# Transformer block: four sequence mixers, then a squared-ReLU MLP, with residuals

A Trainium2 kernel in Tile, and a series of changes to it. Each change is traced through the code, then its result is given.

The sequence is processed in two halves of `TH` = 512 positions. Inputs multiplied by the `g_pre` gain are split into high and low F32R parts, projected on TensorE, and run through RWKV, HGRN, attention and LRU mixers whose results go to `mixd` in DRAM. `out_mm` multiplies them by `wout`, collects sums of squares in `ss` and evacuates PSUM into `yo` tiles; `residual` applies the inverse RMS, the `gpost` gain and the residual input, and stores to `x1d`. `part2` runs the squared-ReLU MLP with block sums and differences in place of a plain blocked product, passing intermediates through `hx` and `tx`. Tile generates the semaphores from the accesses to each tile, and the tags with fixed `bufs` bound how many tiles live at once.

## The inputs

The reference program's inputs, by name, type and shape:

~~~text
x: float32 [1, 1024, 1024]
norm_mix_pre: float32 [1, 1024]
norm_mix_post: float32 [1, 1024]
norm_mlp_pre: float32 [1, 1024]
norm_mlp_post: float32 [1, 1024]
w_in: float32 [1, 1024, 3200]
w_out: float32 [1, 1024, 1024]
attn_rel_bias: float32 [1, 4, 513]
hgrn_lb_logits: float32 [1, 256]
hgrn_norm: float32 [1, 256]
rwkv_mu: float32 [1, 896]
rwkv_w0: float32 [1, 256]
rwkv_w2: float32 [1, 32, 256]
rwkv_a0: float32 [1, 256]
rwkv_a2: float32 [1, 32, 256]
rwkv_g2: float32 [1, 64, 256]
rwkv_k_k: float32 [1, 256]
rwkv_k_a: float32 [1, 256]
rwkv_r_k: float32 [1, 4, 64]
rwkv_ln_w: float32 [1, 256]
rwkv_ln_b: float32 [1, 256]
lru_conv_w: float32 [1, 4, 256]
lru_conv_b: float32 [1, 256]
lru_wa: float32 [1, 4, 64, 64]
lru_ba: float32 [1, 256]
lru_wx: float32 [1, 4, 64, 64]
lru_bx: float32 [1, 256]
lru_lambda: float32 [1, 256]
mlp_w1: float32 [1, 1024, 4096]
mlp_w2: float32 [1, 4096, 1024]
~~~

## The kernel

This version passes the check below. Parts that the changes do not touch are left out, as marked.

~~~python
import math
from contextlib import ExitStack
import concourse.bass as bass
import concourse.tile as tile
from concourse import mybir
from concourse._compat import with_exitstack
F32 = mybir.dt.float32
F32R = mybir.dt.float32r
BF16 = mybir.dt.bfloat16
I32 = mybir.dt.int32
AF = mybir.ActivationFunctionType
ALU = mybir.AluOpType
AX = mybir.AxisListType
MULT, ADD, SUB, MAX, MIN = ALU.mult, ALU.add, ALU.subtract, ALU.max, ALU.min
PSUM = bass.MemoryType.PSUM
DRAM = bass.MemoryType.DRAM
P = 128
D = 1024
SEQ = 1024
TH = 512
NK = 8
NHID = 32
NA, NB, NC, ND = 16, 11, 6, 3
NHI, NLO = 8, 9
PB = {"fm": 2, "pa": 2, "py": 1, "ph": 1}
CH = 64
RMS_EPS = 1e-6
GN_EPS = 64 * 1e-5
GELU_C = math.sqrt(2.0 / math.pi)
DECAY_C = math.exp(-0.5)
PRIO_UP = 200
NFILL = 4
NWR, NHL, NHO, NS1, NHL2, NHL3, NHO2, NR2, NXR, NJ = 4, 6, 2, 6, 12, 2, 6, 8, 4, 2
KORD = ((0, 1, 2, 3, 4, 5, 6, 7), (4, 5, 6, 7, 2, 3, 0, 1))
PO0 = (("fm", "fm", "pa", "pa"), ("fm", "fm", "pa", "pa"))
PO1 = (("fm", "fm", "pa", "pa"), ("py", "fm", "pa", "ph"))
NQ = NHID // 4
NTAIL = 2
ORDER = ("RALH", "RHAL")
PRIO = {"p1": 130, "R1": 200, "Rs00": 535, "Ah30": 730, "Rs11": 30, "Hq0": 400, "Ah11": 400, "At1": 400,
# ... lines 41 to 44 left out
LEVELS = (32, 16, 8, 4, 2, 1)
VEC = {}
# ... lines 47 to 51 left out
NVEC = _n
W_LO, W_K, W_R, W_V = 2560, 2048, 1792, 2304
H_Q, H_F, H_I, H_G = 768, 1024, 1280, 1536
A_Q, A_K, A_V = 0, 256, 512
L_X, L_G = 2688, 2944
def win_groups():
    fm = [W_LO, W_K, W_K + P, W_R, W_R + P, W_V, W_V + P, H_F, H_F + P, H_Q, H_Q + P]
    out = [(c, P) for c in fm]
    out += [(H_I, 256), (H_G, 256)]
    out += [(c, P) for c in (A_K, A_K + P, A_Q, A_Q + P)]
    out += [(A_V, 256)]
    out += [(c, P) for c in (L_X, L_X + P, L_G, L_G + P)]
    return out
@with_exitstack
def body(ctx: ExitStack, tc: tile.TileContext, A: dict, out: bass.AP, dbg=None, stop_after=None):
    nc = tc.nc
    V, S, G, T = nc.vector, nc.scalar, nc.gpsimd, nc.tensor
    const = ctx.enter_context(tc.tile_pool(name="const", bufs=1))
    dram = ctx.enter_context(tc.tile_pool(name="dram", bufs=1, space=DRAM))
    small = ctx.enter_context(tc.tile_pool(name="small", bufs=2))
    uid = [0]
    sec = ExitStack()
    def at(*key):
        sec.close()
        n = PRIO.get("".join(map(str, key)), 0)
        if n:
            sec.enter_context(tc.high_priority(offset=n))
    def nm(base):
        uid[0] += 1
        return f"{base}_{uid[0]}"
    def bank(name, tag="pa"):
        return psp.tile([P, 512], F32, tag=tag, name=nm(name), bufs=PB[tag])
    def bank2(name):
        return psp.tile([P, 2, 512], F32, tag="pb", name=nm(name), bufs=1)
    def load(name, shape, pool=const):
        t = pool.tile(shape, F32, tag=name, name=name)
        nc.sync.dma_start(t[:], A[name])
        return t
    vecs = const.tile([P, NVEC], F32, tag="vecs", name="vecs")
    ident = const.tile([P, P], F32, tag="ident", name="ident")
    ones = const.tile([P, P], F32, tag="ones", name="ones")
    G.memset(ones[:], 1.0)
    bcol = const.tile([P, 4], F32, tag="bcol", name="bcol")
# ... lines 95 to 98 left out
    warm = const.tile([P, 1], F32, tag="warm", name="warm")
    S.activation(warm[:], bcol[:, 0:1], AF.Sqrt)
    B_EPS, B_LN, B_4EPS, B_GN = (bcol[:, i:i + 1] for i in range(4))
    def vec(name, i=0):
        c = VEC[name] + i
        return vecs[:, c:c + 1]
    consts = {}
    def load_consts():
# ... lines 107 to 112 left out
        lm8 = keep.tile([P, 6 * CH], mybir.dt.uint8, tag="lm8", name="lm8")
        V.tensor_copy(lm8[:], lm)
        consts["lmask"] = lm8
        om = keep.tile([P, 25], F32, tag="om", name="om")
# ... lines 117 to 122 left out
    def wraw(src):
        raw = wpool[0].tile([P, 1024], F32, tag="wr", name=nm("wr"), bufs=2)
        nc.sync.dma_start(raw[:], src)
        return raw
    def wload(src, eng=None):
        return wparts(wraw(src), eng)
    def wparts(raw, eng=None):
        wp = wpool[0]
        hi = wp.tile([P, 1024], F32R, tag="wh", name=nm("wh"))
        S.copy(hi[:], raw[:])
        lo = wp.tile([P, 1024], F32R, tag="wl", name=nm("wl"))
        (eng or G).tensor_tensor(lo[:], raw[:], hi[:].bitcast(F32), SUB)
        return hi, lo
    def split(eng_lo, hi, lo, src, scale=None):
        S.copy(hi, src)
        eng_lo.tensor_tensor(lo, src, hi.bitcast(F32), SUB)
    part1 = ctx.enter_context(ExitStack())
    wpool = [part1.enter_context(tc.tile_pool(name="wp", bufs=2))]
    psp_ = ctx.enter_context(ExitStack())
    psp = psp_.enter_context(tc.tile_pool(name="psp", bufs=1, space=PSUM))
    hp = part1.enter_context(tc.tile_pool(name="hp", bufs=8))
    ma = part1.enter_context(tc.tile_pool(name="ma", bufs=2))
    right = ctx.enter_context(ExitStack())
    keep = right.enter_context(tc.tile_pool(name="keep", bufs=1, side="right"))
    mx = right.enter_context(tc.tile_pool(name="mx", bufs=2, side="right"))
    def u(name, dt=F32):
        return ma.tile([P, 512], dt, tag="ua", name=nm(name), bufs=NA)
    def u3(name, w, dt=F32):
        return ma.tile([P, 512 // w, w], dt, tag="ua", name=nm(name), bufs=NA)
    def ub(name, dt=F32):
        return mx.tile([P, 512], dt, tag="ub", name=nm(name), bufs=NB)
    def uc(name, dt=F32):
        return mx.tile([P, 512], dt, tag="uc", name=nm(name), bufs=NC)
    def ud(name, dt=F32):
        return mx.tile([P, 512], dt, tag="ud", name=nm(name), bufs=ND)
    def ub3(name, w, dt=F32):
        return mx.tile([P, 512 // w, w], dt, tag="ub", name=nm(name), bufs=NB)
    def w4(name, shape):
        return mx.tile(shape, F32, tag="w4", name=nm(name), bufs=2)
    early = {}
    lastc = keep.tile([P, 7], F32, name="lastc")
    x3c = [keep.tile([P, 3], F32, name=f"x3c{j}") for j in range(2)]
    hlast = [keep.tile([P, 1], F32, name=f"hlast{j}") for j in range(2)]
    kk = [keep.tile([P, SEQ], F32, name=f"kk{j}") for j in range(2)]
    vv = keep.tile([P, NK, 256], F32, name="vv")
    sp8 = keep.tile([P, 4], F32, name="sp8")
    zqs = [keep.tile([P, 4, 2, CH], F32, name=f"zq{i}") for i in range(2)]
    rs_ = [keep.tile([P, 4], F32, name=f"rs{i}") for i in range(2)]
    rb_ = [keep.tile([P, TH], F32, name=f"rb{i}") for i in range(2)]
    Sbds = [keep.tile([P, 2, P], F32, name=f"Sbd{i}") for i in range(2)]
    hS = [keep.tile([P, CH], F32, name=f"hS{j}") for j in range(2)]
# ... lines 174 to 178 left out
    x1d = dram.tile([SEQ, D], F32, name="x1d")
    mixd = [dram.tile([NK, P, TH], F32, name=f"mixd{i}") for i in range(2)]
    def parts_in(hf, k, h):
        hi = hp.tile([P, TH], F32R, tag="hh", name=nm("hh"), bufs=NHI)
        S.mul(hi[:], h[:], vec("g_pre", k))
        lo = hp.tile([P, TH], F32R, tag="hl", name=nm("hl"), bufs=NLO)
        V.scalar_tensor_tensor(lo[:], h[:], vec("g_pre", k), hi[:].bitcast(F32), MULT, SUB)
        return hi, lo
    def xload(hf, k, tile):
        h = tile([P, TH], F32, name=nm("xT"))
        nc.sync.dma_start(h[:], A["xT"][:, k, hf * TH:(hf + 1) * TH])
        return h
    def inv_rms(pss, rs):
        S.activation(rs[:], pss, AF.Sqrt, bias=B_EPS, scale=1.0 / D)
        V.reciprocal(rs[:], rs[:])
    def spread(hf):
        rb = bank("rb")
        for t in range(4):
            dg = small.tile([P, P], F32, tag="pdg", name=nm("pdg"))
            V.tensor_scalar(dg[:], ident[:], rs_[hf][:, t:t + 1], None, MULT)
            T.matmul(rb[:, t * P:(t + 1) * P], ones[:], dg[:], start=True, stop=True)
        S.copy(rb_[hf][:], rb[:])
    def prep0():
# ... lines 202 to 204 left out
        for k in range(NK):
            xs.append(xload(0, k, lambda s, d, name: hp.tile(s, d, tag="hl", name=name, bufs=NLO)))
# ... lines 207 to 217 left out
    def stats(hf):
        ss = small.tile([P, 4, 2], F32, tag="prs", name=nm("prs"))
        for t in range(4):
            for n in range(2):
                xt = ub("xsq")
                nc.sync.dma_start(xt[:], A["x"][hf * TH + t * P:hf * TH + (t + 1) * P, n * 512:(n + 1) * 512])
                S.activation(xt[:], xt[:], AF.Square, accum_out=ss[:, t, n:n + 1])
        V.tensor_tensor(rs_[hf][:], ss[:, :, 0], ss[:, :, 1], ADD)
        inv_rms(rs_[hf][:], rs_[hf])
    def prep1():
        hs = []
        for k in range(NK):
            h = xload(1, k, lambda s, d, name: hp.tile(s, d, tag="hl", name=name, bufs=NLO))
            hs.append(parts_in(1, k, h))
        return hs
    done = {}
    def proj_pair(hs, *cols):
        w = [early.pop(c) if c in early else wload(wsrc[c][0]) for c in cols]
        pss = [bank("fm", "fm") for _ in cols]
        for k in range(NK):
            for ps, (wh, wl) in zip(pss, w):
                mm_in(ps, wh, wl, hs, k)
        done.update(zip(cols, pss))
    def mm_in(ps, wh, wl, hs, k):
        hi, lo = hs[k]
        ks = slice(k * P, (k + 1) * P)
        T.matmul(ps[:], wh[:, ks], hi[:], start=(k == 0), stop=False, skip_group_check=True)
        T.matmul(ps[:], wl[:, ks], hi[:], start=False, stop=False, skip_group_check=True)
        T.matmul(ps[:], wh[:, ks], lo[:], start=False, stop=(k == NK - 1), skip_group_check=True)
    def proj_fm(hs, col):
        if col in done:
            return done.pop(col)
        wh, wl = wload(wsrc[col][0])
        ps = bank("fm", "fm")
        for k in range(NK):
            mm_in(ps, wh, wl, hs, k)
        return ps
# ... lines 255 to 270 left out
    def c3(ap, t=CH):
        return ap.rearrange("p (c t) -> p c t", t=t)
    rw_state = {}
    def rwkv_shift(hf, ps, j, name):
# ... lines 275 to 281 left out
        if hf == 0:
            V.tensor_copy(xs[:, 0:1], tmp[:, 0:1])
            V.tensor_copy(lastc[:, j:j + 1], pc[:, TH - 1:TH])
        else:
            V.scalar_tensor_tensor(xs[:, 0:1], lastc[:, j:j + 1], vec("mu", j), tmp[:, 0:1], MULT, ADD)
        return xs
    def rwkv(hf, hs):
# ... lines 289 to 299 left out
        lam = small.tile([P, 2, 8], F32, tag="lam", name=nm("lam"))
        for j in range(2):
# ... lines 302 to 313 left out
            E = u("E")
# ... lines 315 to 328 left out
            S.activation(sq[:], k[:], AF.Square, scale=vec("k_k", j))
            pss = bank("pss")
            for t in range(4):
                T.matmul(pss[:, 2 * t:2 * t + 2], sq[:, t * P:(t + 1) * P], consts["bones"][:],
                         start=True, stop=True)
            n2 = small.tile([P, 8], F32, tag="n2", name=nm("n2"))
            V.tensor_scalar(n2[:], pss[:, 0:8], 1e-24, None, MAX)
            V.reciprocal(n2[:], n2[:])
            pnb = bank("pnb")
# ... lines 338 to 358 left out
            for t in range(4):
                T.transpose(pv[:, t * P:(t + 1) * P], v[:, t * P:(t + 1) * P], ident[:])
            vj = u3("vt", P)
            S.copy(vj[:], pv[:].rearrange("p (t f) -> p t f", f=P))
            vt.append(vj)
# ... lines 364 to 367 left out
        bon = small.tile([P, 16], F32, tag="bon", name=nm("bon"))
        S.copy(bon[:], pbon[:, 0:16])
        QUADS = ((0, 0), (1, 1), (0, 1), (1, 0))
        def half(i):
            return slice(64 * i, 64 * i + 64)
        at("Rc", hf)
        Ld, Lo = u3("Ld", 32), u3("Lo", 32)
        plt = bank2("plt")
        for ti in range(4):
# ... lines 377 to 390 left out
        d1 = dram.tile([P, 16, 16], F32, tag="d1", name=nm("d1"), bufs=2)
        d2 = dram.tile([2, P, 16, 16], F32, tag="d2", name=nm("d2"), bufs=2)
        d1v = d1[:].rearrange("(n b) s t -> b s n t", b=8)
        d2v = d2[:].rearrange("k (n b) s t -> k b s n t", b=8)
        for b in range(8):
            c = 16 * (b % 2)
            nc.sync.dma_start(d1v[b], Ld[16 * b:16 * b + 16, :, c:c + 16])
        Lw = u3("Lb", 16)
        Lb, T0 = Lw[:, 0:16, :], Lw[:, 16:32, :]
        nc.sync.dma_start(Lb, d1[:])
        X2 = u3("X", 16)
        X, XTt = X2[:, 0:16, :], X2[:, 16:32, :]
        G.memset(X, 0.0)
        G.memset(X.rearrange("p r c -> p (r c)")[:, 0:256:17], 1.0)
        XT = w4("XT", [P, 16, CH])
        X11, AB = u3("X11", 32), w4("AB", [P, 16, 48])
        G.memset(XT[:], 0.0)
        G.memset(X11[:], 0.0)
        G.memset(AB[:, :, 16:32], 0.0)
        tmpx = T0.rearrange("p r c -> p (r c)")
        for jj in range(15):
            nr, ncl = 15 - jj, jj + 1
            tv = tmpx[:, 0:nr * ncl].rearrange("p (r c) -> p r c", c=ncl)
            V.tensor_tensor(tv, Lb[:, jj, jj + 1:16].unsqueeze(2).to_broadcast([P, nr, ncl]),
                            X[:, jj, 0:ncl].unsqueeze(1).to_broadcast([P, nr, ncl]), MULT)
            V.tensor_tensor(X[:, jj + 1:16, 0:ncl], X[:, jj + 1:16, 0:ncl], tv, ADD)
# ... lines 417 to 429 left out
        quarters = [slice(32 * b, 32 * b + 16) for b in range(4)]
        p0 = bank("p0")
        p03 = p0[:, 0:256].rearrange("p (n c) -> p n c", c=16)
        for n in range(16):
            for r in quarters:
                T.matmul(p03[r, n, :], Ld[r, n, 16:32], AB[r, n, 0:16], start=True, stop=True)
        for r in quarters:
            S.copy(T0[r], p03[r])
        pt_ = bank("p0")
        p0t = pt_[:, 0:256].rearrange("p (n c) -> p n c", c=16)
        p0n = pt_[:, 256:512].rearrange("p (n c) -> p n c", c=16)
        for n in range(16):
            for b, r in enumerate(quarters):
                T.matmul(p0t[r, n, :], T0[r, n, :], AB[r, n, 32:48], start=True, stop=True)
                if b % 2 == 0:
                    T.matmul(p0n[32 * b:32 * b + 32, n, :], AB[r, n, 16:48], T0[r, n, :], start=True, stop=True)
        for b, r in enumerate(quarters):
            c = 32 * (b % 2)
# ... lines 448 to 453 left out
        for n in range(16):
            for c in range(2):
                T.matmul(p13[64 * c + 32:64 * c + 64, n, :], Lo[64 * c:64 * c + 32, n, :],
                         X11[64 * c:64 * c + 32, n, :], start=True, stop=True)
        T1 = u3("T1", 32)
        for c in range(2):
            r = slice(64 * c + 32, 64 * c + 64)
# ... lines 461 to 467 left out
        for c in range(2):
            r = slice(64 * c, 64 * c + 32)
            S.copy(XT[r, :, 32:64], p23[r])
        ysb = [u3("ysb", 256) for _ in range(2)]
        st = small.tile([P, 16, 6], F32, tag="st", name=nm("st"), bufs=1)
        mv = small.tile([P, 16, 2], F32, tag="mv", name=nm("mv"), bufs=1)
        for uu in range(2):
            for i in range(2):
# ... lines 476 to 493 left out
                for j in range(2):
                    T.transpose(pbk[:, j * P:(j + 1) * P], be[j][:, ti * P:(ti + 1) * P], ident[:])
                    T.transpose(pbk[:, (2 + j) * P:(3 + j) * P], kt[j][:, ti * P:(ti + 1) * P], ident[:])
                bk = u3("bk", P)
                S.copy(bk[:], pbk[:].rearrange("p (n f) -> p n f", f=P))
                py = bank("py", "py")
                Rs = mx.tile([P, 256], F32, tag="Rs", name=nm("Rs"), bufs=2)
                Us = mx.tile([P, 256], F32, tag="Us", name=nm("Us"), bufs=2)
# ... lines 502 to 509 left out
                for cc in range(2):
# ... lines 511 to 514 left out
                    if Sbd is not None:
# ... lines 516 to 520 left out
                        SL = mx.tile([P, 2, P], F32, tag="SL", name=nm("SL"), bufs=1)
# ... lines 522 to 541 left out
                    for p in range(2):
                        q = slice(64 * p, 64 * p + 64)
                        for j in range(2):
                            if Sbd is None:
                                V.tensor_scalar(Sn[q, j, q], psS[q, j * CH:(j + 1) * CH], lam[q, j, c:c + 1], None, MULT)
                            else:
                                V.scalar_tensor_tensor(Sn[q, j, q], psS[q, j * CH:(j + 1) * CH], lam[q, j, c:c + 1],
                                                       SL[q, j, q], MULT, ADD)
# ... lines 550 to 560 left out
        rstd = small.tile([P, 16], F32, tag="grs", name=nm("grs"), bufs=1)
# ... lines 562 to 587 left out
    def to_mix(y, hf, f0, tile2k, ptag):
        for j in range(2):
            pm = bank("pm", ptag)
            for t in range(4):
                T.transpose(pm[:, t * P:(t + 1) * P], y[t // 2][:, t % 2, j * P:(j + 1) * P], ident[:])
            m = tile2k("mx")
            S.copy(m[:], pm[:])
            nc.sync.dma_start(mixd[hf][f0 + j], m[:])
    def hgrn(hf, hs):
# ... lines 597 to 599 left out
        kp = mx.tile([P, 2, 512], F32, tag="kp", name=nm("kp"), bufs=1)
# ... lines 601 to 642 left out
        for j in range(2):
# ... lines 644 to 683 left out
            dots = small.tile([P, 4, 2], F32, tag="dots", name=nm("dots"))
# ... lines 685 to 688 left out
            lamz = small.tile([P, 8], F32, tag="lamz", name=nm("lamz"))
# ... lines 690 to 733 left out
            ms = small.tile([P, 8], F32, tag="hms", name=nm("hms"))
# ... lines 735 to 748 left out
    def attention(hf, hs):
# ... lines 750 to 762 left out
        for j in range(2):
            bias = mx.tile([P, 2, 640], F32, tag="bias", name=nm("bias"), bufs=1)
            for t in range(4):
# ... lines 766 to 774 left out
                scs = [mx.tile([P, 640], F32, tag="sc", name=nm("sc"), bufs=2) for _ in range(2)]
                stat2 = small.tile([P, 2, 4], F32, tag="stat", name=nm("stat"), bufs=2)
# ... lines 777 to 792 left out
                for p in range(2):
# ... lines 794 to 796 left out
                    pt = mx.tile([P, 5, P], F32, tag="pt", name=nm("pt"), bufs=2)
# ... lines 798 to 805 left out
                rn = mx.tile([P, P], F32, tag="rn", name=nm("rn"), bufs=3)
# ... lines 807 to 819 left out
    def lru_setup():
        lam = consts["lam"][:]
        w = [keep.tile([P, 2], F32, name=f"lw{i}") for i in range(4)]
# ... lines 823 to 837 left out
    def lru(hf, hs):
# ... lines 839 to 841 left out
        cvp = mx.tile([P, 2, TH], F32, tag="cvp", name=nm("cvp"), bufs=1)
        for j in range(2):
# ... lines 844 to 855 left out
            for i in range(2):
# ... lines 857 to 859 left out
                if i == 0:
# ... lines 861 to 865 left out
                    V.scalar_tensor_tensor(g[:], g[:], 1.0, e[:], ADD, MULT)
                else:
                    S.activation(g[:], pg[:], AF.Tanh, scale=0.5, bias=om[:, 13 + j:14 + j])
                pgs.append(g)
# ... lines 870 to 879 left out
        for j in range(2):
            a, gi, sq = st[j]
            V.tensor_tensor(gi[:], gi[:], sq, MULT)
            V.tensor_tensor_scan(sq, a[:], gi[:], 0.0 if hf == 0 else hlast[j][:], MULT, ADD)
            if hf == 0:
                G.tensor_copy(hlast[j][:], sq[:, TH - 1:TH])
        for j in range(2):
# ... lines 887 to 898 left out
            nc.sync.dma_start(mixd[hf][6 + j], hh)
    gm = []
    def out_load(hf, land=None):
        mhl = {}
        for k in KORD[hf]:
            m = land[k] if land else hp.tile([P, TH], F32, tag="hl", name=nm("mraw"), bufs=NLO)
            nc.sync.dma_start(m[:], mixd[hf][k])
            hi = hp.tile([P, TH], F32R, tag="hh", name=nm("mh"), bufs=NHI)
            lo = hp.tile([P, TH], F32R, tag="hl", name=nm("ml"), bufs=NLO)
            split(V, hi[:], lo[:], m[:])
            mhl[k] = (hi, lo)
        return mhl
    def out_mm(hf, mhl):
        if hf == 0:
            for n in range(2):
                gm.append(u("gpost"))
                nc.sync.dma_start(gm[n][:], A["gpost"][:, n * 512:(n + 1) * 512])
        ss = small.tile([P, 4, 2], F32, tag="oss", name=nm("oss"))
        ys = {}
        for n in range(2):
            pss = [bank("po", tag) for tag in (PO1 if n else PO0)[hf]]
            for k2 in KORD[hf][::2]:
                k2 //= 2
                wh, wl = wload(A["wout"][n, k2], V if hf else G)
                for t in range(4):
                    for c in range(2):
                        k = 2 * k2 + c
                        hi, lo = mhl[k]
                        tsl = slice(t * P, (t + 1) * P)
                        cs = slice(c * 512, (c + 1) * 512)
                        T.matmul(pss[t][:], hi[:, tsl], wh[:, cs], start=(k == KORD[hf][0]), stop=False)
                        T.matmul(pss[t][:], hi[:, tsl], wl[:, cs], start=False, stop=False)
                        T.matmul(pss[t][:], lo[:, tsl], wh[:, cs], start=False, stop=(k == KORD[hf][-1]))
            for t in range(4):
                y = u("yo")
                S.activation(y[:], pss[t][:], AF.Square, accum_out=ss[:, t, n:n + 1])
                V.tensor_copy(y[:], pss[t][:])
                ys[t, n] = y
        return ys, ss
    def residual(hf, ys, ss):
        rs = small.tile([P, 4], F32, tag="ors", name=nm("ors"))
        V.tensor_tensor(rs[:], ss[:, :, 0], ss[:, :, 1], ADD)
        inv_rms(rs[:], rs)
        s2 = small.tile([P, 4, 2], F32, tag="oss", name=nm("oss"))
        xs = {}
        for t in range(4):
            for n in (1, 0):
                xt = u("xres")
                nc.sync.dma_start(xt[:], A["x"][hf * TH + t * P:hf * TH + (t + 1) * P, n * 512:(n + 1) * 512])
                xs[t, n] = xt
        for t in range(4):
            r = slice(hf * TH + t * P, hf * TH + (t + 1) * P)
            for n in (1, 0):
                ns = slice(n * 512, (n + 1) * 512)
                y = ys[t, n]
                xt = xs[t, n]
                V.scalar_tensor_tensor(y[:], y[:], rs[:, t:t + 1], gm[n][:], MULT, MULT)
                (V if n else G).tensor_tensor(y[:], y[:], xt[:], ADD)
                nc.sync.dma_start(x1d[r, ns], y[:])
                S.activation(xt[:], y[:], AF.Square, accum_out=s2[:, t, n:n + 1])
        r2 = small.tile([P, 4], F32, tag="mrs", name=nm("mrs"))
        V.tensor_tensor(r2[:], s2[:, :, 0], s2[:, :, 1], ADD)
        inv_rms(r2[:], r2)
        for t in range(4):
            for n in range(2):
                y = ys[t, n]
                if n:
                    V.tensor_scalar(y[:], y[:], r2[:, t:t + 1], None, MULT)
                else:
                    S.mul(y[:], y[:], r2[:, t:t + 1])
    def part2():
        right.close()
        pw1 = ctx.enter_context(tc.tile_pool(name="pw1", bufs=1, side="right", reuse_waits="tile"))
        ctx2 = ctx.enter_context(ExitStack())
        pb0 = ctx2.enter_context(tc.tile_pool(name="pb0", bufs=1, side="right", reuse_waits="tile"))
        raw0_ = ctx2.enter_context(ExitStack())
        praw0 = raw0_.enter_context(tc.tile_pool(name="praw0", bufs=1, side="right", reuse_waits="tile"))
        raw0 = [praw0.tile([P, TH], F32, name=f"raw0{k}") for k in range(NK)]
        B1 = [(pb0.tile([P, TH], F32R, name=f"b1h{k}"), pb0.tile([P, TH], F32R, name=f"b1l{k}")) for k in range(NK)]
        def raw(name):
            return pw1.tile([P, 1024], F32, tag="wr", name=nm(name), bufs=NWR)
        nhl = [0]
        hl2 = []
        def hl(name):
            nhl[0] += 1
            if hl2 and nhl[0] % (NHL + hl2[-1][1]) >= NHL:
                t = hl2[-1][0].tile([P, 2, 512], F32R, tag="hl2", name=nm(name), bufs=hl2[-1][1])
            else:
                t = pw1.tile([P, 2, 512], F32R, tag="hl", name=nm(name), bufs=NHL)
            return t
        def parts(src, name, eng):
            t = hl(name)
            S.copy(t[:, 0, :], src)
            eng.tensor_tensor(t[:, 1, :], src, t[:, 0, :].bitcast(F32), SUB)
            return t[:, 0, :], t[:, 1, :]
        hx = [[dram.tile([P, 2, 512], F32, name=f"hx{i}_{q}") for q in range(NQ)] for i in range(7)]
        tx = [[dram.tile([P, 2, 512], F32, name=f"tx{i}_{q}") for q in range(NQ)] for i in range(3)]
        def mm1(ps, w, b, start, stop):
            wh, wl = w
            for k in range(4):
                ks = slice(k * P, (k + 1) * P)
                bh, bl = b[k]
                T.matmul(ps[:], wh[:, ks], bh[:], start=(start and k == 0), stop=False, skip_group_check=True)
                T.matmul(ps[:], wh[:, ks], bl[:], start=False, stop=False, skip_group_check=True)
                T.matmul(ps[:], wl[:, ks], bh[:], start=False, stop=(stop and k == 3), skip_group_check=True)
        def relu2(dst, src):
            S.activation(dst, src, AF.Relu)
            S.activation(dst, dst, AF.Square)
        def ho(name):
            return pw1.tile([P, 512], F32, tag="ho", name=nm(name), bufs=NHO)
        def ho2(name):
            return psc.tile([P, 512], F32, tag="ho2", name=nm(name), bufs=NHO2)
        def put(p, i, h):
            nc.sync.dma_start(hx[i][p // 2][:, p % 2, :], h[:])
        def w2_sums(p):
            b = psc.tile([P, 3, 512], F32, tag="w2s", name=nm("w2s"), bufs=1)
            ps_ = slice(512 * (p % 2), 512 * (p % 2) + 512)
            b11, b12, b22 = (b[:, i, :] for i in range(3))
            for i, c in enumerate((0, 1, 3)):
                nc.sync.dma_start(b[:, i, :], A["w2"][c, p // 2][:, ps_])
            V.tensor_tensor(b22, b22, b12, SUB)
            V.tensor_tensor(b12, b12, b11, SUB)
            V.tensor_tensor(b11, b22, b11, ADD)
            for i, t in enumerate((b12, b11, b22)):
                nc.sync.dma_start(tx[i][p // 2][:, p % 2, :], t)
        def w1load(c):
            r = raw("w1")
            nc.sync.dma_start(r[:], A["w1"][c])
            return r
        def up_first(p):
            r0 = w1load(2 * p)
            w = [parts(r0[:, i * 512:(i + 1) * 512], "w11", G) for i in range(2)]
            a = bankm("pa_")
            mm1(a, w[0], B1[0:4], True, True)
            s1 = pw1.tile([P, 512], F32, tag="s1", name=nm("s1"), bufs=NS1)
            S.copy(s1[:], a[:])
            return r0, a, s1, w[1]
        def up_c11(p, a, w):
            mm1(a, w, B1[4:8], False, True)
            h = ho("ho")
            relu2(h[:], a[:])
            put(p, 0, h)
            return h
        def up_rest(p, r0, a, s1, w12):
            if p < NFILL:
                r0 = w1load(2 * p)
            r1 = w1load(2 * p + 1)
            A11, A12, A21, A22 = r0[:, 0:512], r0[:, 512:], r1[:, 0:512], r1[:, 512:]
            V.tensor_tensor(A21, A21, A22, ADD)
            w = parts(A21, "s1", V)
            yield
            c = bankm("pc_")
            mm1(c, w, Bt[1], True, True)
            s5 = psc.tile([P, 512], F32, tag="s5", name=nm("s5"), bufs=2)
            S.copy(s5[:], c[:])
            yield
            V.tensor_tensor(A21, A21, A11, SUB)
            b = bankm("pb_")
            mm1(b, parts(A21, "s2", V), Bt[2], True, True)
            s6 = psc.tile([P, 512], F32, tag="s6", name=nm("s6"), bufs=2)
            V.tensor_tensor(s6[:], s1[:], b[:], ADD)
            yield
            V.tensor_tensor(A11, A22, A21, SUB)
            d = bankm("pd_")
            mm1(d, parts(A11, "s3", G), Bt[3], True, True)
            V.tensor_tensor(s5[:], s5[:], d[:], ADD)
            yield
            if p >= NFILL:
                h11 = up_c11(p, a, w12)
            else:
                h11 = ho("ho")
                nc.sync.dma_start(h11[:], hx[0][p // 2][:, p % 2, :])
            V.tensor_tensor(A12, A12, A21, SUB)
            mm1(c, parts(A12, "s4", V), Bt[0], False, True)
            h21 = ho2("h21")
            V.tensor_tensor(h21[:], s6[:], c[:], ADD)
            relu2(h21[:], h21[:])
            yield
            mm1(d, parts(A22, "w22", V), Bt[4], False, True)
            w2_sums(p)
            h22 = ho2("h22")
# ... lines 1080 to 1087 left out
            V.tensor_tensor(t1[:], h21[:], h22[:], ADD)
            V.tensor_tensor(h21[:], h11[:], h21[:], SUB)
            V.tensor_tensor(t2[:], t1[:], h11[:], SUB)
            V.tensor_tensor(t4[:], h12[:], t2[:], SUB)
            for i, t in ((4, t1), (6, h21), (5, t2), (2, t4)):
                put(p, i, t)
# ... lines 1094 to 1101 left out
        def h2t(ys, k, newbank):
            ps = newbank("h2")
            for t in range(4):
                T.transpose(ps[:, t * P:(t + 1) * P], ys[t, k // 4][:, (k % 4) * P:(k % 4 + 1) * P], ident[:])
            return ps
        at("Oh0")
        for k in range(NK):
# ... lines 1109 to 1112 left out
            S.copy(B1[k][0][:], raw0[k][:])
            V.scalar_tensor_tensor(B1[k][1][:], ps[:], vec("g_mlp", k), B1[k][0][:].bitcast(F32), MULT, SUB)
        at("Om1")
        y1, ss1 = out_mm(1, m1)
# ... lines 1117 to 1120 left out
        ps2 = ctx.enter_context(tc.tile_pool(name="ps2", bufs=1, space=PSUM, reuse_waits="tile"))
        def bankm(name):
            return ps2.tile([P, 512], F32, tag="m", name=nm(name), bufs=8)
        fst = []
        def fill(n):
            for p in range(0, n, 2):
                q = range(p, min(p + 2, n))
                for p in q:
                    fst.append(up_first(p))
                for p in q:
                    up_c11(p, fst[p][1], fst[p][3])
# ... lines 1132 to 1135 left out
        pb1 = pb1_.enter_context(tc.tile_pool(name="pb1", bufs=1, reuse_waits="tile"))
        Bt = [[(pb1.tile([P, TH], F32R, name=f"bt{i}h{k}"), pb1.tile([P, TH], F32R, name=f"bt{i}l{k}"))
               for k in range(4)] for i in (1, 2, 3, 0, 4)]
        Bt.insert(0, Bt.pop(3))
        raw1_ = pb1_.enter_context(ExitStack())
        praw1 = raw1_.enter_context(tc.tile_pool(name="praw1", bufs=1, reuse_waits="tile"))
        raw1 = [praw1.tile([P, TH], F32, name=f"raw1{k}") for k in range(NK)]
        def bsplit(i, k, src, eng):
            split(eng, Bt[i][k][0][:], Bt[i][k][1][:], src)
        gens = [up_rest(p, *fst[p]) for p in range(2)]
        with tc.high_priority(offset=PRIO_UP):
# ... lines 1147 to 1149 left out
        at("T")
        b12, b22 = [z[:] for z in raw1[0:4]], [z[:] for z in raw1[4:8]]
        b11, b21 = [z[:] for z in raw0[0:4]], [z[:] for z in raw0[4:8]]
        for k in kh:
            pt = h2t(y1, k, bankm)
            V.scalar_tensor_tensor(b11[k], pt[:], vec("g_mlp", k), b11[k], MULT, SUB)
            bsplit(1, k, b11[k], V if k % 2 else G)
            S.mul(b12[k], pt[:], vec("g_mlp", k))
        for k in kh:
            pt = h2t(y1, k + 4, bankm)
            V.scalar_tensor_tensor(b11[k], pt[:], vec("g_mlp", k + 4), b11[k], MULT, SUB)
            bsplit(2, k, b11[k], V if k % 2 else G)
            S.mul(b22[k], pt[:], vec("g_mlp", k + 4))
        for k in kh:
            V.tensor_tensor(b12[k], b22[k], b12[k], SUB)
            bsplit(3, k, b12[k], V if k % 2 else G)
        for k in kh:
            bsplit(0, k, b22[k], V if k % 2 else G)
        for k in kh:
            V.tensor_tensor(b11[k], b21[k], b11[k], SUB)
            bsplit(4, k, b11[k], V if k % 2 else G)
        at()
        raw1_.close()
        raw0_.close()
        psc = pb1_.enter_context(tc.tile_pool(name="psc", bufs=1, reuse_waits="tile"))
        hl2.append((psc, NHL3))
        at("U0")
# ... lines 1177 to 1180 left out
        for p in range(2, NHID // 2):
            at("U", p)
            for _ in up_rest(p, *(fst[p] if p < NFILL else up_first(p))):
                pass
        at()
        ctx2.close()
        p2r, p2h, p2a = (ctx.enter_context(tc.tile_pool(name=f"p2{x}", bufs=1, reuse_waits="tile"))
                         for x in "rha")
        hl2.append((p2h, NHL2))
        gml = p2a.tile([P, D], F32, name="gml")
        c11, c12, c21, c22 = ([p2a.tile([P, 512], F32, name=f"c{n}{t}") for t in range(4)] for n in (11, 12, 21, 22))
        nraw = [0]
        def raw2(name):
            nraw[0] += 1
            if nraw[0] % (NWR + NR2) < NWR:
                return raw(name)
            return p2r.tile([P, 1024], F32, tag="wr2", name=nm(name), bufs=NR2)
        def load(src, name):
            r = raw2(name)
            nc.sync.dma_start(r[:], src)
            return r
        def split2(r, name):
            h, l = hl(name), hl(name)
            h_, l_ = (z[:].rearrange("p a b -> p (a b)") for z in (h, l))
            S.copy(h_, r[:])
            V.tensor_tensor(l_, r[:], h_.bitcast(F32), SUB)
            return h, l
        W2 = lambda c: (lambda q: load(A["w2"][c, q], "wb"))
        TX = lambda i: (lambda q: load(tx[i][q][:].rearrange("p a b -> p (a b)"), "wt"))
        def t4(q):
            r, r2 = W2(2)(q), TX(1)(q)
            V.tensor_tensor(r[:], r[:], r2[:], SUB)
            return r
        def mm2(banks, x, y, t, i, start, stop):
            (ah, al), (bh, bl) = x, y
            tsl = slice(t * P, (t + 1) * P)
            o = banks[t][:]
            T.matmul(o, ah[:, i, tsl], bh[:, i, :], start=start, stop=False, skip_group_check=True)
            T.matmul(o, ah[:, i, tsl], bl[:, i, :], start=False, stop=False, skip_group_check=True)
            T.matmul(o, al[:, i, tsl], bh[:, i, :], start=False, stop=stop, skip_group_check=True)
# ... lines 1221 to 1236 left out
        def whole(*a):
            for _ in product(*a):
                pass
        def four():
            return [bankm("q") for _ in range(4)]
        ss = small.tile([P, 8, 4], F32, tag="fss", name="fss", bufs=1)
        def square(src, r, j):
            junk = p2a.tile([P, 512], F32, tag="junk", name=nm("junk"), bufs=NJ)
            S.activation(junk[:], src, AF.Square, accum_out=ss[:, r, j:j + 1])
        def xres(r):
            xt = p2a.tile([P, 1024], F32, tag="xr", name=nm("x1r"), bufs=NXR)
            nc.sync.dma_start(xt[:], x1d[r * P:(r + 1) * P, :])
            return xt
        def finish(r, c, j, rs, xt):
            js = slice(j * 512, (j + 1) * 512)
            V.scalar_tensor_tensor(c[:], c[:], rs, xt[:, js], MULT, ADD)
            nc.sync.dma_start(out[r * P:(r + 1) * P, js], c[:])
        nc.sync.dma_start(gml[:], A["gmlp"])
# ... lines 1255 to 1286 left out
        for t in range(4):
            xt = xres(t)
            finish(t, c11[t], 0, ss[:, t, 3:4], xt)
            finish(t, c12[t], 1, ss[:, t, 3:4], xt)
        at("G", 5)
        whole(6, TX(2), b, False)
# ... lines 1293 to 1311 left out
    def early_by(n):
        return tc.high_priority(offset=n) if n else ExitStack()
# ... lines 1314 to 1401 left out
def kernel(**inputs):
    import concourse.bacc as bacc
    from concourse.bass_utils import run_bass_kernel_spmd
    a = pack(inputs)
    nc = bacc.Bacc("TRN2", target_bir_lowering=False, num_devices=1)
    aps = {k: nc.dram_tensor(f"in_{k}_dram", v.shape, mybir.dt.from_np(v.dtype), kind="ExternalInput").ap()
           for k, v in a.items()}
    o = nc.dram_tensor("out_0_dram", (SEQ, D), F32, kind="ExternalOutput").ap()
    with tile.TileContext(nc) as tc:
        body(tc, aps, o)
    r = run_bass_kernel_spmd(nc, [{f"in_{k}_dram": v for k, v in a.items()}], core_ids=[0])
    return r.results[0]["out_0_dram"].reshape(1, SEQ, D)
~~~

## The check

Each version is built for the chip and then run in the instruction-level simulator with its race detector on. The run must end, and the outputs must be finite and agree with the reference within bounds. A version can fail by a data race (a PSUM bank conflict among them), a semaphore race, a deadlock, NaN or inf, wrong values, a read of memory that it has not written, or a refusal by the build. The simulator fills memory that was never written with NaN and refuses most reads of bytes that still belong to an earlier tile. Tile gives a tile its slot at its first write; tiles of one tag take their slots in the order in which the code first writes them, while other ready work may be reordered; a deadlock over slots is found when the kernel is built.

## Change 1, to the kernel above

~~~diff
--- before.py
+++ after.py
@@ -131,7 +131,7 @@
         hi = wp.tile([P, 1024], F32R, tag="wh", name=nm("wh"))
         S.copy(hi[:], raw[:])
         lo = wp.tile([P, 1024], F32R, tag="wl", name=nm("wl"))
-        (eng or G).tensor_tensor(lo[:], raw[:], hi[:].bitcast(F32), SUB)
+        V.tensor_tensor(lo[:], raw[:], hi[:].bitcast(F32), SUB)
         return hi, lo
     def split(eng_lo, hi, lo, src, scale=None):
         S.copy(hi, src)
@@ -932,7 +932,7 @@
             for t in range(4):
                 y = u("yo")
                 S.activation(y[:], pss[t][:], AF.Square, accum_out=ss[:, t, n:n + 1])
-                V.tensor_copy(y[:], pss[t][:])
+                V.tensor_tensor(y[:], pss[t][:], gm[n][:], MULT)
                 ys[t, n] = y
         return ys, ss
     def residual(hf, ys, ss):
@@ -952,8 +952,7 @@
                 ns = slice(n * 512, (n + 1) * 512)
                 y = ys[t, n]
                 xt = xs[t, n]
-                V.scalar_tensor_tensor(y[:], y[:], rs[:, t:t + 1], gm[n][:], MULT, MULT)
-                (V if n else G).tensor_tensor(y[:], y[:], xt[:], ADD)
+                V.scalar_tensor_tensor(y[:], y[:], rs[:, t:t + 1], xt[:], MULT, ADD)
                 nc.sync.dma_start(x1d[r, ns], y[:])
                 S.activation(xt[:], y[:], AF.Square, accum_out=s2[:, t, n:n + 1])
         r2 = small.tile([P, 4], F32, tag="mrs", name=nm("mrs"))
@@ -1027,7 +1026,7 @@
             return r
         def up_first(p):
             r0 = w1load(2 * p)
-            w = [parts(r0[:, i * 512:(i + 1) * 512], "w11", G) for i in range(2)]
+            w = [parts(r0[:, i * 512:(i + 1) * 512], "w11", V) for i in range(2)]
             a = bankm("pa_")
             mm1(a, w[0], B1[0:4], True, True)
             s1 = pw1.tile([P, 512], F32, tag="s1", name=nm("s1"), bufs=NS1)
@@ -1060,7 +1059,7 @@
             yield
             V.tensor_tensor(A11, A22, A21, SUB)
             d = bankm("pd_")
-            mm1(d, parts(A11, "s3", G), Bt[3], True, True)
+            mm1(d, parts(A11, "s3", V), Bt[3], True, True)
             V.tensor_tensor(s5[:], s5[:], d[:], ADD)
             yield
             if p >= NFILL:
@@ -1153,21 +1152,21 @@
         for k in kh:
             pt = h2t(y1, k, bankm)
             V.scalar_tensor_tensor(b11[k], pt[:], vec("g_mlp", k), b11[k], MULT, SUB)
-            bsplit(1, k, b11[k], V if k % 2 else G)
+            bsplit(1, k, b11[k], V)
             S.mul(b12[k], pt[:], vec("g_mlp", k))
         for k in kh:
             pt = h2t(y1, k + 4, bankm)
             V.scalar_tensor_tensor(b11[k], pt[:], vec("g_mlp", k + 4), b11[k], MULT, SUB)
-            bsplit(2, k, b11[k], V if k % 2 else G)
+            bsplit(2, k, b11[k], V)
             S.mul(b22[k], pt[:], vec("g_mlp", k + 4))
         for k in kh:
             V.tensor_tensor(b12[k], b22[k], b12[k], SUB)
-            bsplit(3, k, b12[k], V if k % 2 else G)
+            bsplit(3, k, b12[k], V)
         for k in kh:
-            bsplit(0, k, b22[k], V if k % 2 else G)
+            bsplit(0, k, b22[k], V)
         for k in kh:
             V.tensor_tensor(b11[k], b21[k], b11[k], SUB)
-            bsplit(4, k, b11[k], V if k % 2 else G)
+            bsplit(4, k, b11[k], V)
         at()
         raw1_.close()
         raw0_.close()
~~~

The change moves several G subtractions to V, multiplies by `gm[n]` while `out_mm` evacuates PSUM, and leaves `residual` one fused scale-and-add with `xt`. Two things are to be checked: whether `ss` is still summed from the unscaled `pss[t]` while `y` receives the gain exactly once, and whether the `ua` slots of `gm` are filled before their earlier reads and held through both halves.

`S.activation(y[:], pss[t][:], AF.Square, accum_out=ss[:, t, n:n + 1])` reads the bank that the matmuls filled and leaves only scratch in `y`. `V.tensor_tensor(y[:], pss[t][:], gm[n][:], MULT)` overwrites that `y`, so Tile orders it after the activation. The page "PSUM — Partial Sum Buffer" of the Trainium skill allows a VectorE instruction one tensor input from PSUM; `pss[t]` is the only one here. So `ss` sums raw squares, and `residual` forms `pss * gm * rs + xt`, with each factor once.

Both `gm` loads stand at the head of `out_mm` for `hf == 0`, and Tile makes each reader wait for its DMA. Among these `ua` tiles of the first half, the first-write order stays two `gpost`, eight `yo`, eight `xres`, so every `yo` write already stood behind the `gm` slots. Each `gm[n]` is read four times per half, last in `out_mm(1, m1)`, and its release depends on all eight reads.

The moved subtractions keep their SBUF operands and their destinations, all starting at partition 0, so V produces the same low parts.

Verdict: it passes the check.

Result: the version passed the check.

## Change 2, on top of change 1

~~~diff
--- before.py
+++ after.py
@@ -932,7 +932,7 @@
             for t in range(4):
                 y = u("yo")
                 S.activation(y[:], pss[t][:], AF.Square, accum_out=ss[:, t, n:n + 1])
-                V.tensor_tensor(y[:], pss[t][:], gm[n][:], MULT)
+                V.tensor_copy(y[:], pss[t][:])
                 ys[t, n] = y
         return ys, ss
     def residual(hf, ys, ss):
~~~

The change makes `out_mm` evacuate each `pss[t]` into `y` with a plain `V.tensor_copy` in place of the multiplication by `gm[n]`. Two things are to be checked: whether the `gpost` gain still reaches `y` exactly once before `residual` adds `xt`, and whether the `ua` slots of the `gm` tiles are released so that later `ua` tiles get theirs.

In the version it starts from, `residual` forms the `y` that it stores in one line per tile: `V.scalar_tensor_tensor(y[:], y[:], rs[:, t:t + 1], xt[:], MULT, ADD)`. Its operands are `y`, `rs` and `xt`; `gm` is not among them. The gain entered earlier, in the `out_mm` multiplication that this diff turns into `V.tensor_copy(y[:], pss[t][:])`.

Following one element from the bank to DRAM gives `y = pss`, then `y = pss * rs + xt`, then `nc.sync.dma_start(x1d[r, ns], y[:])`. The kernel above stores `pss * rs * gm + xt`. The gain therefore reaches `y` zero times, in both halves and for both `n`. The sum `ss` comes from `pss` and cannot make up for it. The wrong `y` also feeds `s2` and the MLP input, and `x1d` returns through `xres` and `finish` to `out`.

The two `gm` tiles are still written by their DMAs from `A["gpost"]`. With no reader in `out_mm` or `residual` to hold them, their release follows that write, so the `ua` slots come back. The numbers in `out` are finite but lack the gain.

Verdict: it gives wrong values.

Result: the version gave wrong values.

~~~text
output 0 (1, 1024, 1024): relative error 3.801e-02 (under 2e-2 is asked for); farthest at (0, 268, 700): 4.466385364532471 for 5.074828624725342
~~~

## Change 3, on top of change 1

~~~diff
--- before.py
+++ after.py
@@ -952,7 +952,8 @@
                 ns = slice(n * 512, (n + 1) * 512)
                 y = ys[t, n]
                 xt = xs[t, n]
-                V.scalar_tensor_tensor(y[:], y[:], rs[:, t:t + 1], xt[:], MULT, ADD)
+                V.scalar_tensor_tensor(y[:], y[:], rs[:, t:t + 1], gm[n][:], MULT, MULT)
+                (V if n else G).tensor_tensor(y[:], y[:], xt[:], ADD)
                 nc.sync.dma_start(x1d[r, ns], y[:])
                 S.activation(xt[:], y[:], AF.Square, accum_out=s2[:, t, n:n + 1])
         r2 = small.tile([P, 4], F32, tag="mrs", name=nm("mrs"))
~~~

The change replaces the fused scale-and-add in `residual` with a multiplication of `y` by `rs` and `gm[n]`, then an addition of `xt` on V or G. Two things are to be checked: whether `y` carries the `gm` gain exactly once when it is stored to `x1d`, and whether the `gm` tiles keep their `ua` slots until the last `residual` has read them.

In the version it starts from, `out_mm` evacuates with `V.tensor_tensor(y[:], pss[t][:], gm[n][:], MULT)`, so `ys[t, n]` already holds `pss * gm` when `residual` receives it. This diff leaves that line alone and puts `V.scalar_tensor_tensor(y[:], y[:], rs[:, t:t + 1], gm[n][:], MULT, MULT)` into `residual`. The new line yields `pss * gm * rs * gm`, and the following addition gives `pss * rs * gm * gm + xt`. The kernel above stores `pss * rs * gm + xt`.

`rs` comes from `ss`, which sums squares of the bare `pss[t]`, so it divides out neither factor. The squared gain enters all eight `y` tiles of each half, goes to `x1d`, and also changes `s2` and hence `r2`. From there it reaches the MLP input, and through `xres` and `finish` the output.

The `gm` tiles now have readers in `out_mm` and in `residual`. Their release depends on every accessor, so both `ua` slots are kept until the second half's `residual` has read them. The storage is valid and the values stay finite, but the gain is applied twice.

Verdict: it gives wrong values.

Result: the version gave wrong values.

~~~text
output 0 (1, 1024, 1024): relative error 3.830e-02 (under 2e-2 is asked for); farthest at (0, 268, 700): 5.755284786224365 for 5.074828624725342
~~~
